# A change to a kernel

A Trainium2 kernel in Tile. Each change is traced through the code before it is run; then its result is given, and at the end why.

## The reference

~~~python
import math
import jax, jax.numpy as jnp
from jax import lax
import numpy as np
D_MODEL = 1024
BATCH = 1
SEQ = 4096
DEPTH = 1
D_MIX = D_MODEL
D_POOL = D_MIX // 2
D_CONV = D_MIX - D_POOL
POOL_WINDOWS = (2, 4, 8, 16)
N_POOL_GROUPS = len(POOL_WINDOWS)
POOL_GROUP_W = D_POOL // N_POOL_GROUPS
CONV_WIDTH = 31
N_CONV_GROUPS = 8
LN_EPS = 1e-5
DEEPNORM_ALPHA = (2.0 * DEPTH) ** 0.25
DEEPNORM_BETA = (8.0 * DEPTH) ** -0.25
IN_SPLITS = (D_POOL, D_POOL, 2 * D_CONV, D_CONV)
D_IN = sum(IN_SPLITS)
kernel_name = "hybrid_pool_conformer_conv_adaln_deepnorm"
def layer_norm(x, eps=LN_EPS):
    x32 = x.astype(jnp.float32)
    mu = jnp.mean(x32, axis=-1, keepdims=True)
    var = jnp.mean(jnp.square(x32 - mu), axis=-1, keepdims=True)
    return ((x32 - mu) * lax.rsqrt(var + eps)).astype(x.dtype)
def causal_multiscale_pool(u):
    b, s, _ = u.shape
    ug = u.reshape(b, s, N_POOL_GROUPS, POOL_GROUP_W).astype(jnp.float32)
    cs = jnp.cumsum(ug, axis=1)
    t = jnp.arange(1, s + 1, dtype=jnp.float32)
    outs = []
    for g, w in enumerate(POOL_WINDOWS):
        cg = cs[:, :, g]
        lagged = jnp.pad(cg[:, :-w], ((0, 0), (w, 0), (0, 0)))
        count = jnp.minimum(t, float(w))[:, None]
        outs.append((cg - lagged) / count)
    pooled = jnp.stack(outs, axis=2)
    return (pooled - ug).astype(u.dtype)
def causal_depthwise_conv(v, w_dw, b_dw):
    y = lax.conv_general_dilated(
        v, w_dw,
        window_strides=(1,),
        padding=[(CONV_WIDTH - 1, 0)],
        dimension_numbers=("NWC", "WIO", "NWC"),
        feature_group_count=v.shape[-1],
    )
    return y + b_dw
def setup_inputs(seed: int = 0) -> dict:
    key = jax.random.key(seed)
    ks = jax.random.split(key, 20)
    f32 = jnp.float32
    nrm = lambda k, shape, s: (jax.random.normal(k, shape, f32) * s)
    inputs = {
        "x": nrm(ks[0], (BATCH, SEQ, D_MODEL), 1.0),
        "c": nrm(ks[1], (BATCH, D_MODEL), 1.0),
        "w_ada": nrm(ks[2], (D_MODEL, 3 * D_MODEL), 0.5 * D_MODEL ** -0.5),
        "b_ada": nrm(ks[3], (3 * D_MODEL,), 0.01),
        "w_in": nrm(ks[4], (D_MODEL, D_IN), D_MODEL ** -0.5),
        "b_in": nrm(ks[5], (D_IN,), 0.01),
        "w_pool": nrm(ks[6], (N_POOL_GROUPS, POOL_GROUP_W, POOL_GROUP_W), DEEPNORM_BETA * POOL_GROUP_W ** -0.5),
        "b_pool": nrm(ks[7], (N_POOL_GROUPS, POOL_GROUP_W), 0.01),
        "ls_pool": 1.0 + nrm(ks[8], (D_POOL,), 0.02),
        "w_dw": nrm(ks[9], (CONV_WIDTH, 1, D_CONV), CONV_WIDTH ** -0.5),
        "b_dw": nrm(ks[10], (D_CONV,), 0.01),
        "ln_conv_g": 1.0 + nrm(ks[11], (D_CONV,), 0.02),
        "ln_conv_b": nrm(ks[12], (D_CONV,), 0.01),
        "w_pw": nrm(ks[13], (D_CONV, D_CONV), DEEPNORM_BETA * D_CONV ** -0.5),
        "b_pw": nrm(ks[14], (D_CONV,), 0.01),
        "w_out": nrm(ks[15], (D_MIX, D_MODEL), DEEPNORM_BETA * D_MIX ** -0.5),
        "b_out": nrm(ks[16], (D_MODEL,), 0.01),
        "ln_post_g": 1.0 + nrm(ks[17], (D_MODEL,), 0.02),
        "ln_post_b": nrm(ks[18], (D_MODEL,), 0.01),
    }
    return inputs
def reference(x, c, w_ada, b_ada, w_in, b_in, w_pool, b_pool, ls_pool, w_dw, b_dw,
              ln_conv_g, ln_conv_b, w_pw, b_pw, w_out, b_out, ln_post_g, ln_post_b):
    for _ in range(DEPTH):
        mod = jax.nn.silu(c) @ w_ada + b_ada
        shift, scale, gate = jnp.split(mod, 3, axis=-1)
        h = layer_norm(x) * (1.0 + scale[:, None, :]) + shift[:, None, :]
        proj = h @ w_in + b_in
        o1 = IN_SPLITS[0]
        o2 = o1 + IN_SPLITS[1]
        o3 = o2 + IN_SPLITS[2]
        u_a, z_a, glu_b, z_b = proj[..., :o1], proj[..., o1:o2], proj[..., o2:o3], proj[..., o3:]
        pooled = causal_multiscale_pool(u_a)
        y_a = jnp.einsum("bsgc,gcd->bsgd", pooled, w_pool) + b_pool
        y_a = y_a.reshape(y_a.shape[0], y_a.shape[1], D_POOL) * ls_pool * jax.nn.silu(z_a)
        v = glu_b[..., :D_CONV] * jax.nn.sigmoid(glu_b[..., D_CONV:])
        v = causal_depthwise_conv(v, w_dw, b_dw)
        v = jax.nn.silu(layer_norm(v) * ln_conv_g + ln_conv_b)
        y_b = (v @ w_pw + b_pw) * jax.nn.silu(z_b)
        y = jnp.concatenate([y_a, y_b], axis=-1) @ w_out + b_out
        x = layer_norm(DEEPNORM_ALPHA * x + gate[:, None, :] * y) * ln_post_g + ln_post_b
    return x
_first_inputs = setup_inputs
def setup_inputs(seed=0):
    import zlib
    import numpy as np
    out = dict(_first_inputs(seed))
    spreads = {}
    factors = {'b_ada': 8.0,
     'b_in': 8.0,
     'b_pool': 8.0,
     'ls_pool': 8.0,
     'b_dw': 8.0,
     'ln_conv_g': 8.0,
     'ln_conv_b': 8.0,
     'b_pw': 8.0,
     'b_out': 8.0,
     'ln_post_g': 2.875,
     'ln_post_b': 5.805}
    for name, (base, spread) in spreads.items():
        noise = np.random.default_rng([zlib.crc32(name.encode()), seed]).standard_normal(out[name].shape)
        drawn = base * np.exp(spread * noise) if base else spread * noise
        out[name] = __import__('jax').numpy.asarray(drawn.astype(out[name].dtype))
    for name, factor in factors.items():
        out[name] = (out[name] * factor).astype(out[name].dtype)
    return out
_narrow_inputs = setup_inputs
def setup_inputs(seed=0):
    out = dict(_narrow_inputs(seed))
    wider = {'ls_pool': 10.66,
     'ln_conv_g': 12.0,
     'ln_conv_b': 12.0,
     'b_pw': 12.0,
     'b_out': 3.46,
     'ln_post_g': 3.25,
     'ln_post_b': 3.23}
    for name, times in wider.items():
        mean = out[name].mean()
        out[name] = (mean + times * (out[name] - mean)).astype(out[name].dtype)
    return out
_drawn_inputs = setup_inputs
def setup_inputs(seed=0):
    import zlib
    import numpy as np
    out = dict(_drawn_inputs(seed))
    spreads = {}
    factors = {}
    for name, (base, spread) in spreads.items():
        noise = np.random.default_rng([zlib.crc32(name.encode()), seed]).standard_normal(out[name].shape)
        drawn = base * np.exp(spread * noise) if base else spread * noise
        out[name] = __import__('jax').numpy.asarray(drawn.astype(out[name].dtype))
    for name, factor in factors.items():
        out[name] = (out[name] * factor).astype(out[name].dtype)
    return out
~~~

## The kernel

This version passes the check below. Parts that the changes do not touch are left out, as marked.

~~~python
import math
from contextlib import ExitStack
import concourse.bass as bass
import concourse.tile as tile
from concourse import mybir
from concourse.masks import make_identity
from concourse._compat import with_exitstack
F32 = mybir.dt.float32
F32R = mybir.dt.float32r
BF16 = mybir.dt.bfloat16
AF = mybir.ActivationFunctionType
ALU = mybir.AluOpType
PSUM = bass.MemoryType.PSUM
DRAM = bass.MemoryType.DRAM
P = 128
S = 4096
D = 1024
DH = 512
T = 512
NSB = S // T
TT = T // P
# ... lines 22 to 42 stand in the diff
    wp = pool("wp")
    xp = pool("xp")
    st = pool("st")
    psa = pool("psa", space=PSUM)
    dr = pool("dr", space=DRAM)
    s2 = pool("s2")
    ident = cst.tile([P, P], F32, name="ident")
    make_identity(nc, ident)
    ones = cst.tile([P, P], F32, name="ones")
# ... lines 52 to 62 stand in the diff
    def acc_bank(name):
        return psa.tile([P, 512], F32, tag="acc", bufs=4, name=name)
    def tp_bank(name):
        return psa.tile([P, 512], F32, tag="tpb", bufs=2, name=name)
    def s2_bank(name):
        return psa.tile([P, 512], F32, tag="s2b", bufs=2, name=name)
    def after(inst, other, sync=False):
# ... lines 70 to 83 stand in the diff
                       ("ls", ls_pool, 4), ("b_dw", b_dw, 4), ("lncg", ln_conv_g, 4),
                       ("lncb", ln_conv_b, 4), ("b_pw", b_pw, 4)):
        view = src if nm == "b_pool" else src.rearrange("(r p) -> r p", p=P)
        nc.scalar.dma_start(vrows[r0 : r0 + n, :], view)
        col[nm] = r0
        r0 += n
    NV = r0
    vps = tp_bank("vps")
# ... lines 92 to 103 stand in the diff
        for kt in range(KT):
            wt = wraw(f"wag_{kt}")
            nc.sync.dma_start(wt, w_ada[kt * P : (kt + 1) * P, 2 * D : 3 * D])
            if kt == 0:
                nc.vector.tensor_scalar(acc, wt, sc[:, 0:1], None, op0=ALU.mult)
            else:
                nc.vector.scalar_tensor_tensor(acc, wt, sc[:, kt : kt + 1], acc, op0=ALU.mult, op1=ALU.add)
    def wada_block(b):
        tiles = []
        for q in range(4):
            if b == 0:
                wt = wp.tile([P, 2, 2, 2 * P], F32, tag=("whi", "wlo")[q % 2], bufs=10, name=f"wa{b}_{q}")
# ... lines 116 to 122 stand in the diff
                                        part * D + b * 256 : part * D + (b + 1) * 256].rearrange(
                                            "(k p) n -> p k n", p=P))
# ... lines 125 to 131 stand in the diff
            if kt == 0:
                nc.vector.tensor_scalar(acc, src, sc[:, 0:1], None, op0=ALU.mult)
            else:
                last = nc.vector.scalar_tensor_tensor(acc, src, sc[:, kt : kt + 1], acc,
                                                      op0=ALU.mult, op1=ALU.add)
        ps = tp_bank(f"mod{b}")
        for i in range(2):
            for j in range(2):
                nc.tensor.matmul(ps[:, 2 * i + j : 2 * i + j + 1], acc[:, 1 - i, j * P : (j + 1) * P],
                                 ones[:, 0:1], start=True, stop=True)
        k0 = 2 * b
        nc.vector.scalar_tensor_tensor(s1[:, k0 : k0 + 2], ps[:, 0:2], 1.0, vec("b_ada", 8 + k0, 2),
                                       op0=ALU.add, op1=ALU.add)
        nc.vector.tensor_tensor(shc[:, k0 : k0 + 2], ps[:, 2:4], vec("b_ada", k0, 2), op=ALU.add)
        nc.vector.tensor_scalar(shn[:, k0 : k0 + 2], shc[:, k0 : k0 + 2], -1.0, None, op0=ALU.mult)
        return last
    def split(hi, lo, src, eng=nc.vector):
        nc.scalar.copy(hi, src)
        eng.tensor_tensor(lo, src, hi.bitcast(F32), op=ALU.subtract)
    def wslot(name):
        return (wp.tile([P, D], F32R, tag="whi", bufs=10, name=f"{name}h"),
                wp.tile([P, D], F32R, tag="wlo", bufs=10, name=f"{name}l"))
    def wraw(name):
# ... lines 155 to 161 stand in the diff
                          w_in[:, n0 * P : (n0 + 1) * P].rearrange("(k p) n -> p k n", p=P))
        return raw
    def win_chunk(n0, eng=nc.vector):
        raw = load_win(n0)
        hi, lo = wslot(f"w{n0}")
        split(hi, lo, raw, eng)
        return hi, lo
    def rstd_from(ve, rs, nmean):
        nc.gpsimd.tensor_tensor(rs[:, 0:1], ve, mhalf[:, 0:1], op=ALU.pow)
        nc.vector.tensor_tensor(rs[:, 1:2], nmean, rs[:, 0:1], op=ALU.mult)
    def stats_dve(src, n, pre, i):
        nh = n // 512
        bs = st.tile([P, nh, 6], F32, tag=f"{pre}bs", bufs=4, name=f"{pre}bs{i}")
        for h in range(nh):
            nc.vector.bn_stats(bs[:, h, :], src[:, h * 512 : (h + 1) * 512])
        mv = st.tile([P, 2], F32, tag=f"{pre}mv", bufs=4, name=f"{pre}mv{i}")
        nc.vector.bn_aggr(mv, bs)
        ve = st.tile([P, 2], F32, tag=f"{pre}ve", bufs=4, name=f"{pre}ve{i}")
        nc.vector.tensor_scalar(ve[:, 0:1], mv[:, 1:2], EPS, None, op0=ALU.add)
        nc.vector.tensor_scalar(ve[:, 1:2], mv[:, 0:1], -1.0, None, op0=ALU.mult)
        rs = st.tile([P, 2], F32, tag=f"{pre}rs", bufs=4, name=f"{pre}rs{i}")
        rstd_from(ve[:, 0:1], rs, ve[:, 1:2])
        return rs
# ... lines 185 to 194 stand in the diff
    shc = cst.tile([P, KT], F32, name="shc")
    shn = cst.tile([P, KT], F32, name="shn")
    gate_bc = cst.tile([P, D], F32, tag="gate", name="gate_bc")
    gbo = cst.tile([P, D], F32, name="gbo")
    bpl = cst.tile([P, MC], F32, name="bpl")
    bu = cst.tile([P, MC], F32, name="bu")
    W = {}
    ph_ctx = ExitStack()
# ... lines 203 to 226 stand in the diff
    def norm_T(sb, bc, k):
        z = ph.tile([P, 2, T], F32, tag="tm", bufs=5, name=f"xk{sb}_{k}")
        nc.sync.dma_start(z, x_t[k * P : (k + 2) * P, sb * T : (sb + 1) * T].rearrange("(k p) s -> p k s", p=P))
        nc.vector.tensor_tensor(z, z, bc[:, 0:1, :].to_broadcast([P, 2, T]), op=ALU.add)
        for j in range(2):
            nc.vector.scalar_tensor_tensor(z[:, j, :], z[:, j, :], s1[:, k + j : k + j + 1], bc[:, 1, :],
                                           op0=ALU.mult, op1=ALU.mult)
        return [z[:, 0, :], z[:, 1, :]]
    def mod_xT(sb, zs, k0):
        xT = []
        for j, z in enumerate(zs):
            k = k0 + j
            h2 = x2_tile(f"x2_{sb}_{k}")
            nc.scalar.activation(h2[:, 0, :], z, AF.Identity, bias=shc[:, k : k + 1])
            nc.vector.scalar_tensor_tensor(h2[:, 1, :], z, shc[:, k : k + 1], h2[:, 0, :].bitcast(F32),
                                           op0=ALU.add, op1=ALU.subtract)
            nc.sync.dma_start(xD[k][sb], h2.bitcast(F32))
            xT.append((h2[:, 0, :], h2[:, 1, :]))
        return xT
    def x2_tile(name):
        return xp.tile([P, 2, T], F32R, tag="x2", bufs=12, name=name)
    def make_xT(sb, tiles, ks):
        xT = []
        for k in ks:
            pb = tp_bank(f"xt{sb}_{k}")
            for t in range(TT):
                transpose(pb[:, t * P : (t + 1) * P], tiles[t][:, k * P : (k + 1) * P])
            h2 = x2_tile(f"x2_{sb}_{k}")
            nc.scalar.activation(h2[:, 0, :], pb, AF.Identity, bias=shc[:, k : k + 1], scale=s1[:, k : k + 1])
            hs = ph.tile([P, T], F32, tag="sg", bufs=2, name=f"hs{sb}_{k}")
# ... lines 257 to 264 stand in the diff
        xT = []
        for k in range(KT):
            h2 = x2_tile(f"x2r_{sb}_{k}")
            nc.gpsimd.dma_start(h2, xD[k][sb].bitcast(F32R))
            xT.append((h2[:, 0, :], h2[:, 1, :]))
        return xT
    def mm3(ps, W, kt, X, first, last):
        a = kt * P
        wh, wl = W[0][:, a : a + P], W[1][:, a : a + P]
        nc.tensor.matmul(ps, wh, X[0], start=first, stop=False)
        nc.tensor.matmul(ps, wh, X[1], start=False, stop=False)
        nc.tensor.matmul(ps, wl, X[0], start=False, stop=last)
    def inproj(xT, Ws, name, bank=acc_bank):
# ... lines 278 to 282 left out
    def fold_u(g, wpl):
# ... lines 284 to 286 left out
        for hb in range(2):
            pb = s2_bank(f"fv{g}_{hb}")
# ... lines 289 to 294 left out
        pb = s2_bank(f"bu{g}")
        nc.tensor.matmul(pb[:, 0:1], wpl[:, g, :], vec("b_in", g), start=True, stop=True)
        nc.scalar.copy(bu[:, g : g + 1], pb[:, 0:1])
    def u_chunk(g):
        raw = wraw(f"wru{g}")
        nc.sync.dma_start(raw, uD[g])
        hi, lo = wslot(f"wu{g}")
        split(hi, lo, raw)
        return hi, lo
    xt_next = [load_x(t) for t in range(TT)]
    for t in range(TT):
        rs = stats_dve(xt_next[t], D, "x", t)
        nc.scalar.activation(xt_next[t], xt_next[t], AF.Identity, bias=rs[:, 1:2], scale=rs[:, 0:1])
# ... lines 308 to 312 left out
    xT = []
    for b in range(4):
        if b < 3:
            wad.append(wada_block(b + 1))
            load_pair(1 + b)
        last = mod_block(b, wad[b])
        xT += make_xT(0, xt_next, range(2 * b, 2 * b + 2))
    for m in range(2):
        W[16 + m] = win_chunk(16 + m, nc.gpsimd)
    for k in range(KT):
        for i in range(2):
# ... lines 324 to 345 stand in the diff
            sg = ph.tile([P, T], F32, tag="sg", bufs=2, name=f"sg{sb}_{m}")
# ... lines 347 to 366 stand in the diff
            nc.sync.dma_start(wpl, w_pool.rearrange("g c d -> c g d"))
            nc.sync.dma_start(lsb[:, :DH], ls_pool.partition_broadcast(P))
            nc.vector.tensor_tensor(wpl, wpl, lsb[:, :DH].rearrange("p (g d) -> p g d", g=MC), op=ALU.mult)
            nc.vector.tensor_tensor(bpl, vec("b_pool", 0, 4), vec("ls", 0, 4), op=ALU.mult)
            for g in range(MC):
                fold_u(g, wpl)
        if sb == 1:
            mod_gate(gbo)
            gb = wraw("gb")
            nc.sync.dma_start(gb, b_ada[2 * D : 3 * D].partition_broadcast(P))
            for h in range(2):
                sl = slice(h * 512, (h + 1) * 512)
                gp = tp_bank(f"gp{h}")
                nc.tensor.matmul(gp, ones, gbo[:, sl], start=True, stop=True)
                nc.vector.tensor_tensor(gate_bc[:, sl], gp, gb[:, sl], op=ALU.add)
# ... lines 382 to 387 stand in the diff
        W[4 + g] = win_chunk(4 + g)
        W[g] = u_chunk(g)
    for n0 in (18, 19):
        W[n0] = win_chunk(n0)
    uh = [None] * MC
    for sb in range(NSB):
        xT = reload_xT(sb)
        for g, w in enumerate(WINDOWS):
            (pz,) = inproj(xT, (W[4 + g],), f"p2z_{sb}_{g}")
# ... lines 397 to 490 stand in the diff
        raw = wraw(f"pwr{q}")
        nc.sync.dma_start(raw.rearrange("p (k n) -> p k n", k=2),
                          w_pw[q * 256 : (q + 1) * 256, :].rearrange("(k p) n -> p k n", p=P))
        hi, lo = wslot(f"wpw{q}")
        split(hi, lo, raw)
        Wpw.append((hi, lo))
    def prep(sb):
# ... lines 498 to 514 stand in the diff
            pb = tp_bank(f"pw{sb}_{m}")
            for k in range(MC):
                a = (k % 2) * DH + m * P
                wh, wl = Wpw[k // 2][0][:, a : a + P], Wpw[k // 2][1][:, a : a + P]
# ... lines 519 to 534 stand in the diff
        for hs in ((0,), (1,)) if fin else ((0, 1),):
            for k in range(KT):
                yh, yl = ys[k][:, 0, t * P : (t + 1) * P], ys[k][:, 1, t * P : (t + 1) * P]
                for lhs, wi, last in ((yh, 0, False), (yh, 1, False), (yl, 0, k == KT - 1)):
                    for h in hs:
                        mm = nc.tensor.matmul(po[h], lhs, Wo[k][wi][:, h * 512 : (h + 1) * 512],
                                              start=(k == 0 and wi == 0 and lhs is yh), stop=last)
                if k == 0 and hs[0] == 0:
                    after(xg, mm)
# ... lines 544 to 554 left out
        else:
            sm = st.tile([P, 3], F32, tag="osm", bufs=4, name=f"osm{i}")
            for h, sl in enumerate(halves):
                nc.vector.scalar_tensor_tensor(r[:, sl], po[h], 1.0, r[:, sl], op0=ALU.mult, op1=ALU.add,
                                               accum_out=sm[:, h : h + 1])
            nc.vector.tensor_scalar(sm[:, 2:3], sm[:, 0:1], sm[:, 1:2], -1.0 / D, op0=ALU.add, op1=ALU.mult)
            jk = junk(f"ojk{i}")
            ss = st.tile([P, 1], F32, tag="oss", bufs=4, name=f"oss{i}")
            nc.scalar.activation(jk, r, AF.Square, bias=sm[:, 2:3], accum_out=ss)
            ve = st.tile([P, 1], F32, tag="ove", bufs=4, name=f"ove{i}")
            nc.vector.tensor_scalar(ve, ss, 1.0 / D, EPS, op0=ALU.mult, op1=ALU.add)
            mean, sub = sm[:, 2:3], ALU.add
            halves = [slice(0, D)]
        rs = st.tile([P, 1], F32, tag="ors", bufs=4, name=f"ors{i}")
        nc.gpsimd.tensor_tensor(rs, ve, mhalf[:, 0:1], op=ALU.pow)
# ... lines 570 to 583 stand in the diff
        raw = wraw(f"wor{k}")
        nc.sync.dma_start(raw, w_out[k * P : (k + 1) * P, :])
        nc.vector.tensor_tensor(raw, raw, gate_bc, op=ALU.mult)
        hi, lo = wslot(f"wo{k}")
        split(hi, lo, raw)
        Wo.append((hi, lo))
    g_bc = cst.tile([P, D], F32, tag="gate", name="g_bc")
    nc.sync.dma_start(g_bc, ln_post_g.partition_broadcast(P))
    b_bc = ph.tile([P, D], F32, name="b_bc", bufs=1)
    nc.sync.dma_start(b_bc, ln_post_b.partition_broadcast(P))
    for sb in range(NSB):
        vs, ys = stage[sb]
        pw_stage(sb, vs, ys)
        if sb + 1 < NSB:
# ... lines 598 to 611 stand in the diff
def kernel(**inputs):
    import numpy as _np
    import concourse.bacc as _bacc
    import concourse.tile as _tile
    from concourse import mybir as _mybir
    from concourse.bass_utils import run_bass_kernel_spmd as _run
# ... lines 618 to 624 stand in the diff
        arrays[f"in_{name}_dram"] = a
        args.append(nc.dram_tensor(f"in_{name}_dram", a.shape, _mybir.dt.from_np(a.dtype), kind="ExternalInput").ap())
    for i, (shape, dtype) in enumerate(_OUTS):
        dt = _mybir.dt.from_np(_np.dtype(dtype))
        args.append(nc.dram_tensor(f"out_{i}_dram", shape, dt, kind="ExternalOutput").ap())
    with _tile.TileContext(nc, schedule_with_timeline_sim=True) as tc:
# ... lines 631 to 634 left out
~~~

## The check

Each version is built for the chip and then run in the instruction-level simulator with its race detector on. The run must end, and the outputs must be finite and agree with the reference within bounds. A version can fail by a data race, a semaphore race, a deadlock, NaN or inf, wrong values, a read of memory that it has not written, or a refusal by the build. The simulator fills memory that was never written with NaN and refuses most reads of bytes that still belong to an earlier tile. Tile gives a tile its slot at its first write; tiles of one tag take their slots in the order in which the code first writes them, while other ready work may be reordered; a deadlock over slots is found when the kernel is built.

## Change 1, to the kernel above

~~~diff
--- before.py
+++ after.py
@@ -22,21 +22,24 @@
 KT = D // P
 MC = DH // P
 CW = 31
-HALO = CW - 1
+HQ = (CW - 1) // 2
+TH = T // 2
 WINDOWS = (2, 4, 8, 16)
-UH = 16
+UH = 8
 EPS = 1e-5
-BLOCKS = ((0, 1), (1, 2), (3, 2), (5, 2))
-LATE = 7
-LAG = -1
-LAID = (1, 2, 3, 4, 5, 6, 7)
+BLOCKS = ((0, 1), (1, 2), (3, 2), (5, 1))
+EARLY = 2
+PERSB = (1, 1, 1, 1, 1, 1, 0, 0)
 ALPHA = 2.0 ** 0.25
 @with_exitstack
 def tile_layer(ctx, tc, x, x_t, w_in_t, c, w_ada, b_ada, w_in, b_in, w_pool, b_pool, ls_pool, w_dw, b_dw,
                ln_conv_g, ln_conv_b, w_pw, b_pw, w_out, b_out, ln_post_g, ln_post_b, out):
     nc = tc.nc
-    xf = x.rearrange("b s d -> (b s) d")
-    of = out.rearrange("b s d -> (b s) d")
+    xv = x.rearrange("b (s i two) d -> (b s) two i d", i=TH, two=2)
+    ov = out.rearrange("b (s i two) d -> (b s) two i d", i=TH, two=2)
+    def tok(view, i):
+        sb, t = i // TT, i % TT
+        return view[sb, t // 2, (t % 2) * P : (t % 2 + 1) * P, :]
     def pool(name, bufs=1, **kw):
         return ctx.enter_context(tc.tile_pool(name=name, bufs=bufs, **kw))
     cst = pool("cst")
@@ -52,11 +55,11 @@
     nc.vector.memset(ones, 1.0)
     mhalf = cst.tile([P, 4], F32, name="mhalf")
     nc.vector.memset(mhalf, -0.5)
-    corr = cst.tile([P, 4, 16], F32, name="corr")
+    corr = cst.tile([P, 4, 2, UH], F32, name="corr")
     nc.gpsimd.memset(corr, 1.0)
     for g, w in enumerate(WINDOWS):
         for t in range(w - 1):
-            nc.gpsimd.memset(corr[:, g, t : t + 1], float(w) / (t + 1))
+            nc.gpsimd.memset(corr[:, g, t % 2, t // 2 : t // 2 + 1], float(w) / (t + 1))
     def transpose(out_ap, in_ap):
         n = in_ap.shape[0]
         return nc.tensor.transpose(out_ap, in_ap, ident[:n, :n])
@@ -70,14 +73,14 @@
         tc.add_manual_dep(inst.ins, other.ins.name,
                           mybir.DependencyInfo(mybir.DependencyClass.Sync if sync else mybir.DependencyClass.NoSync, mybir.DependencyReason.DATA),
                           reason="issue order")
-    crow = st.tile([P, P], F32, tag="rows", bufs=1, name="crow")
+    crow = s2.tile([P, P], F32, tag="cto", bufs=2, name="crow", padded_shape=[P, T])
     nc.sync.dma_start(crow[:8, :], c.rearrange("b (r p) -> (b r) p", p=P))
     cps = tp_bank("cps")
     transpose(cps[:, :8], crow[:8, :])
     sc = cst.tile([P, 8], F32, name="sc")
     nc.scalar.activation(sc, cps[:, :8], AF.Sigmoid)
     nc.vector.tensor_tensor(sc, sc, cps[:, :8], op=ALU.mult)
-    vrows = st.tile([P, P], F32, tag="rows2", bufs=1, name="vrows")
+    vrows = s2.tile([P, P], F32, tag="cto", bufs=2, name="vrows", padded_shape=[P, T])
     col = {}
     r0 = 0
     for nm, src, n in (("b_ada", b_ada, 24), ("b_in", b_in, 20), ("b_pool", b_pool, 4),
@@ -92,12 +95,16 @@
     transpose(vps[:, :NV], vrows[:NV, :])
     cols = cst.tile([P, NV], F32, name="cols")
     nc.vector.tensor_copy(cols, vps[:, :NV])
-    wrows = st.tile([P, P], F32, tag="rows", bufs=1, name="wrows")
+    wrows = s2.tile([P, P], F32, tag="cto", bufs=2, name="wrows", padded_shape=[P, T])
     nc.scalar.dma_start(wrows[: CW * MC, :], w_dw.rearrange("j o (m p) -> (j o m) p", p=P))
     wps = tp_bank("wps")
     transpose(wps[:, : CW * MC], wrows[: CW * MC, :])
     wdw = cst.tile([P, CW * MC], F32, name="wdw")
     nc.vector.tensor_copy(wdw, wps[:, : CW * MC])
+    wsum = cst.tile([P, HQ + 1, MC], F32, name="wsum")
+    wd3 = wdw.rearrange("p (j m) -> p j m", m=MC)
+    nc.vector.tensor_tensor(wsum[:, :HQ, :], wd3[:, 0 : CW - 1 : 2, :], wd3[:, 1:CW:2, :], op=ALU.add)
+    nc.vector.tensor_copy(wsum[:, HQ, :], wd3[:, CW - 1, :])
     def vec(nm, i=0, n=1):
         return cols[:, col[nm] + i : col[nm] + i + n]
     def mod_gate(acc):
@@ -116,7 +123,8 @@
             elif b == 1:
                 wt = xp.tile([P, 2, 2, 2 * P], F32, tag="x2", bufs=12, name=f"wa{b}_{q}")
             else:
-                wt = s2.tile([P, 2, 2, 2 * P], F32, tag="ca", bufs=6, name=f"wa{b}_{q}")
+                wt = s2.tile([P, 2, 2, 2 * P], F32, tag="ca", bufs=6, name=f"wa{b}_{q}",
+                             padded_shape=[P, 2, 2, HQ // 2 + 2 * P + 1])
             for part in range(2):
                 nc.sync.dma_start(wt[:, :, part, :],
                                   w_ada[q * 256 : (q + 1) * 256,
@@ -125,7 +133,7 @@
             tiles.append(wt)
         return tiles
     def mod_block(b, wts):
-        acc = s2.tile([P, 2, 2 * P], F32, tag="cn", bufs=4, name=f"macc_{b}")
+        acc = s2.tile([P, 2, 2 * P], F32, tag="bc", bufs=2, name=f"macc_{b}", padded_shape=[P, 2, DH])
         last = None
         for kt in range(KT):
             src = wts[kt // 2][:, kt % 2]
@@ -155,7 +163,7 @@
         return st.tile([P, D], F32, tag="wraw", bufs=2, name=name)
     def load_win(n0):
         if n0 in (9, 13):
-            raw = s2.tile([P, D], F32, tag="cv", bufs=2, name=f"wr{n0}", padded_shape=[P, HALO + 2 * T])
+            raw = s2.tile([P, D], F32, tag="cv", bufs=2, name=f"wr{n0}", padded_shape=[P, 2 * (HQ + T + 1)])
         else:
             raw = wraw(f"wr{n0}")
         nc.sync.dma_start(raw.rearrange("p (k n) -> p k n", k=KT),
@@ -185,10 +193,11 @@
     def junk(name):
         return ph.tile([P, D], BF16, tag="hs", bufs=2 if "x" in name else 1, name=name)
     xD = [[dr.tile([P, 2, T], F32, name=f"xD{k}_{sb}") for sb in range(NSB)] for k in range(KT)]
-    vD = [[dr.tile([P, T], F32, name=f"vD{m}_{sb}") for sb in range(NSB)] for m in range(MC)]
-    tD = [[dr.tile([P, T], F32, name=f"tD{m}_{sb}") for sb in range(NSB)] for m in range(MC)]
-    zD = [[dr.tile([P, T], F32, name=f"zD{m}_{sb}") for sb in range(NSB)] for m in range(MC)]
-    yD = [[dr.tile([P, T], F32, name=f"yD{m}_{sb}") for sb in range(NSB)] for m in range(MC)]
+    vD = [[dr.tile([P, 2, TH], F32, name=f"vD{m}_{sb}") for sb in range(NSB)] for m in range(MC)]
+    tD = [[dr.tile([P, 2, TH], F32, name=f"tD{m}_{sb}") for sb in range(NSB)] for m in range(MC)]
+    zD = [[dr.tile([P, 2, T], F32, name=f"zD{q}_{sb}") for sb in range(NSB)] for q in range(2)]
+    yD = [[dr.tile([P, 2, T], F32, name=f"yD{q}_{sb}") for sb in range(NSB)] for q in range(2)]
+    cD = [dr.tile([4 * TT, P], F32, name=f"cD{sb}") for sb in range(NSB)]
     rD = [dr.tile([8, P], F32, name=f"rD{sb}") for sb in range(NSB)]
     uD = [dr.tile([P, D], F32, name=f"uD{g}") for g in range(MC)]
     s1 = cst.tile([P, KT], F32, name="s1")
@@ -203,24 +212,28 @@
     ph = ph_ctx.enter_context(tc.tile_pool(name="ph1", bufs=1, reuse_waits="tile"))
     def load_x(i):
         xt = ph.tile([P, D], F32, tag="tm", bufs=5, name=f"x{i}")
-        nc.sync.dma_start(xt, xf[i * P : (i + 1) * P, :])
+        nc.sync.dma_start(xt, tok(xv, i))
         return xt
+    def col_stats(src, n, nmean, rstd, name):
+        sm = st.tile([P, 3], F32, tag="sm", bufs=4, name=f"sm{name}")
+        nc.scalar.activation(src, src, AF.Identity, accum_out=sm[:, 0:1])
+        nc.vector.tensor_scalar(nmean, sm[:, 0:1], -1.0 / n, None, op0=ALU.mult)
+        nc.scalar.activation(src, src, AF.Square, bias=nmean, accum_out=sm[:, 1:2])
+        nc.vector.tensor_scalar(sm[:, 2:3], sm[:, 1:2], 1.0 / n, EPS, op0=ALU.mult, op1=ALU.add)
+        nc.gpsimd.tensor_tensor(rstd, sm[:, 2:3], mhalf[:, 0:1], op=ALU.pow)
+    def to_rows(pb, cs, dst, name):
+        n = cs.shape[1]
+        transpose(pb[:n, :P], cs)
+        rows = st.tile([n, P], F32, tag="rows8", bufs=2, name=f"rows{name}", padded_shape=[4 * TT, P])
+        nc.scalar.copy(rows, pb[:n, :P])
+        nc.sync.dma_start(dst, rows)
     def row_stats(sb):
-        cs = st.tile([P, 8], F32, tag="xcs", bufs=2, name=f"xcs{sb}")
+        cs = st.tile([P, 8], F32, tag="cs", bufs=2, name=f"xcs{sb}")
         for t in range(TT):
             i = sb * TT + t
             xt = load_x(i)
-            sm = st.tile([P, 3], F32, tag="xsm", bufs=4, name=f"xsm{i}")
-            nc.scalar.activation(xt, xt, AF.Identity, accum_out=sm[:, 0:1])
-            nc.vector.tensor_scalar(cs[:, t : t + 1], sm[:, 0:1], -1.0 / D, None, op0=ALU.mult)
-            nc.scalar.activation(xt, xt, AF.Square, bias=cs[:, t : t + 1], accum_out=sm[:, 1:2])
-            nc.vector.tensor_scalar(sm[:, 2:3], sm[:, 1:2], 1.0 / D, EPS, op0=ALU.mult, op1=ALU.add)
-            nc.gpsimd.tensor_tensor(cs[:, 4 + t : 5 + t], sm[:, 2:3], mhalf[:, 0:1], op=ALU.pow)
-        pb = tp_bank(f"xcp{sb}")
-        transpose(pb[:8, :P], cs)
-        rows = st.tile([8, P], F32, tag="xrows", bufs=2, name=f"xrows{sb}")
-        nc.scalar.copy(rows, pb[:8, :P])
-        nc.sync.dma_start(rD[sb], rows)
+            col_stats(xt, D, cs[:, t : t + 1], cs[:, 4 + t : 5 + t], f"x{i}")
+        to_rows(tp_bank(f"xcp{sb}"), cs, rD[sb], f"x{sb}")
         bc = ph.tile([P, 2, T], F32, tag="tm", bufs=5, name=f"xbc{sb}")
         nc.sync.dma_start(bc, rD[sb].rearrange("(a t) p -> a (t p)", a=2).partition_broadcast(P))
         return bc
@@ -257,8 +270,6 @@
             nc.scalar.activation(hs, h2[:, 0, :].bitcast(F32), AF.Identity, bias=shn[:, k : k + 1])
             nc.vector.scalar_tensor_tensor(h2[:, 1, :], pb, s1[:, k : k + 1], hs,
                                            op0=ALU.mult, op1=ALU.subtract)
-            if sb > 0:
-                nc.sync.dma_start(xD[k][sb], h2.bitcast(F32))
             xT.append((h2[:, 0, :], h2[:, 1, :]))
         return xT
     def reload_xT(sb):
@@ -324,22 +335,8 @@
             after(nc.sync.dma_start(xD[k][0][:, i, :], xT[k][i].bitcast(F32)), last, True)
     for sb in range(NSB):
         if sb + 1 < NSB:
-            laid = sb + 1 in LAID
-            if laid:
-                bc = row_stats(sb + 1)
-                zs = norm_T(sb + 1, bc, 0) + norm_T(sb + 1, bc, 2)
-            else:
-                xt_next = [load_x((sb + 1) * TT + t) for t in range(TT)]
-                for t in range(TT):
-                    i = (sb + 1) * TT + t
-                    sm = st.tile([P, 6], F32, tag="xsm", bufs=4, name=f"xsm{i}")
-                    jk = [ph.tile([P, D], BF16, tag="v", bufs=2, name=f"xj{i}_{q}") for q in range(2)]
-                    nc.scalar.activation(jk[0], xt_next[t], AF.Identity, accum_out=sm[:, 0:1])
-                    nc.vector.tensor_scalar(sm[:, 1:2], sm[:, 0:1], -1.0 / D, None, op0=ALU.mult)
-                    nc.scalar.activation(jk[1], xt_next[t], AF.Square, bias=sm[:, 1:2], accum_out=sm[:, 2:3])
-                    nc.vector.tensor_scalar(sm[:, 3:4], sm[:, 2:3], 1.0 / D, EPS, op0=ALU.mult, op1=ALU.add)
-                    rstd_from(sm[:, 3:4], sm[:, 4:6], sm[:, 1:2])
-                    nc.scalar.activation(xt_next[t], xt_next[t], AF.Identity, bias=sm[:, 5:6], scale=sm[:, 4:5])
+            bc = row_stats(sb + 1)
+            zs = norm_T(sb + 1, bc, 0) + norm_T(sb + 1, bc, 2)
         for m in range(MC):
             pa, pg = inproj(xT, (W[8 + m], W[12 + m]), f"p1_{sb}_{m}",
                             s2_bank if sb == 0 and m == 2 else acc_bank)
@@ -347,20 +344,17 @@
             nc.scalar.activation(sg, pg, AF.Sigmoid, bias=vec("b_in", 12 + m))
             v = ph.tile([P, T], F32, tag="v", bufs=2, name=f"v{sb}_{m}")
             nc.vector.scalar_tensor_tensor(v, pa, vec("b_in", 8 + m), sg, op0=ALU.add, op1=ALU.mult)
-            nc.sync.dma_start(vD[m][sb], v)
+            nc.sync.dma_start(vD[m][sb].rearrange("p two i -> p (two i)"), v)
         if sb + 1 < NSB:
-            if laid:
-                xT_next = mod_xT(sb + 1, zs, 0)
-                zs = norm_T(sb + 1, bc, 4) + norm_T(sb + 1, bc, 6)
-            else:
-                xT_next = make_xT(sb + 1, xt_next, range(4))
+            xT_next = mod_xT(sb + 1, zs, 0)
+            zs = norm_T(sb + 1, bc, 4) + norm_T(sb + 1, bc, 6)
         for m in range(2):
             (pz,) = inproj(xT, (W[16 + m],), f"p1z_{sb}_{m}")
             sg = ph.tile([P, T], F32, tag="sg", bufs=2, name=f"sgz{sb}_{m}")
             nc.scalar.activation(sg, pz, AF.Silu, bias=vec("b_in", 16 + m))
-            nc.sync.dma_start(zD[m][sb], sg)
+            nc.sync.dma_start(zD[0][sb][:, m, :], sg)
         if sb + 1 < NSB:
-            xT = xT_next + (mod_xT(sb + 1, zs, 4) if laid else make_xT(sb + 1, xt_next, range(4, KT)))
+            xT = xT_next + mod_xT(sb + 1, zs, 4)
         if sb == 0:
             wpl = s2.tile([P, MC, P], F32, tag="cto", bufs=2, name="wpl")
             lsb = wraw("lsb")
@@ -382,6 +376,7 @@
             nc.sync.dma_start(gbo, b_out.partition_broadcast(P))
             nc.vector.tensor_tensor(gbo, gbo, gate_bc, op=ALU.mult)
     ph_ctx.close()
+    lt = pool("lt", reuse_waits="tile")
     ph_ctx = ExitStack()
     ph = ph_ctx.enter_context(tc.tile_pool(name="ph2", bufs=1, reuse_waits="tile"))
     for g in range(MC):
@@ -397,94 +392,132 @@
             sz = ph.tile([P, T], F32, tag="sz", bufs=3, name=f"sz{sb}_{g}")
             nc.scalar.activation(sz, pz, AF.Silu, bias=vec("b_in", 4 + g))
             (pu,) = inproj(xT, (W[g],), f"p2u_{sb}_{g}")
-            u = ph.tile([P, UH + T], F32, tag="u", bufs=3, name=f"u{sb}_{g}")
+            u = ph.tile([P, 2, UH + TH], F32, tag="u", bufs=3, name=f"u{sb}_{g}")
             if sb == 0:
-                nc.vector.memset(u[:, :UH], 0.0)
+                nc.vector.memset(u[:, :, :UH], 0.0)
             else:
-                nc.scalar.copy(u[:, :UH], uh[g])
-            nc.scalar.activation(u[:, UH:], pu, AF.Identity, bias=bu[:, g : g + 1])
+                nc.scalar.copy(u[:, :, :UH], uh[g])
+            nc.scalar.activation(u[:, :, UH:], pu.rearrange("p (two i) -> p two i", two=2), AF.Identity,
+                                 bias=bu[:, g : g + 1])
             if sb + 1 < NSB:
-                uh[g] = st.tile([P, UH], F32, tag=f"uh{g}", bufs=2, name=f"uh{sb}_{g}")
-                nc.scalar.copy(uh[g], u[:, T:])
-            cur, d = u, 1
-            while d < w:
-                nx = ph.tile([P, UH + T], F32, tag="us", bufs=2, name=f"us{sb}_{g}_{d}")
-                lo = UH - w + 2 * d
-                nc.vector.tensor_tensor(nx[:, lo:], cur[:, lo:], cur[:, lo - d : UH + T - d], op=ALU.add)
-                cur, d = nx, 2 * d
+                uh[g] = st.tile([P, 2, UH], F32, tag=f"uh{g}", bufs=2, name=f"uh{sb}_{g}")
+                nc.scalar.copy(uh[g], u[:, :, TH:])
+            los = [UH]
+            while 2 ** len(los) < w:
+                los.insert(0, los[0] - w // 2 ** (len(los) + 1))
+            cur = u
+            for e, lo in enumerate(los):
+                nx = ph.tile([P, 2, UH + TH], F32, tag="us", bufs=2, name=f"us{sb}_{g}_{e}")
+                if e == 0:
+                    nc.vector.tensor_tensor(nx[:, 0, lo:], u[:, 0, lo:], u[:, 1, lo - 1 : UH + TH - 1], op=ALU.add)
+                    nc.vector.tensor_tensor(nx[:, 1, lo:], u[:, 1, lo:], u[:, 0, lo:], op=ALU.add)
+                else:
+                    d = 2 ** (e - 1)
+                    nc.vector.tensor_tensor(nx[:, :, lo:], cur[:, :, lo:], cur[:, :, lo - d : UH + TH - d],
+                                            op=ALU.add)
+                cur = nx
             if sb == 0:
-                nc.vector.tensor_tensor(cur[:, UH : UH + 16], cur[:, UH : UH + 16], corr[:, g, :], op=ALU.mult)
+                nc.vector.tensor_tensor(cur[:, :, UH : 2 * UH], cur[:, :, UH : 2 * UH], corr[:, g], op=ALU.mult)
             p = ph.tile([P, T], F32, tag="pp", bufs=2, name=f"pp{sb}_{g}")
-            nc.vector.scalar_tensor_tensor(p, cur[:, UH:], 1.0 / w, u[:, UH:], op0=ALU.mult, op1=ALU.subtract)
+            nc.vector.scalar_tensor_tensor(p.rearrange("p (two i) -> p two i", two=2), cur[:, :, UH:], 1.0 / w,
+                                           u[:, :, UH:], op0=ALU.mult, op1=ALU.subtract)
             nc.vector.scalar_tensor_tensor(p, p, bpl[:, g : g + 1], sz, op0=ALU.add, op1=ALU.mult)
-            nc.sync.dma_start(yD[g][sb], p)
+            nc.sync.dma_start(yD[g // 2][sb][:, g % 2, :], p)
         for m in range(2, 4):
             (pz,) = inproj(xT, (W[16 + m],), f"p2b_{sb}_{m}")
             sz = ph.tile([P, T], F32, tag="sz", bufs=3, name=f"szb{sb}_{m}")
             nc.scalar.activation(sz, pz, AF.Silu, bias=vec("b_in", 16 + m))
-            nc.sync.dma_start(zD[m][sb], sz)
+            nc.sync.dma_start(zD[1][sb][:, m - 2, :], sz)
     ph_ctx.close()
-    def conv(b, m, s0, n, v, a):
-        N = n * T
+    def conv(m, s0, n, v, tmp, a):
+        N = n * TH
         if s0 == 0:
-            nc.vector.memset(v[:, :HALO], 0.0)
+            nc.vector.memset(v[:, :, :HQ], 0.0)
         else:
-            nc.sync.dma_start(v[:, :HALO], vD[m][s0 - 1][:, T - HALO :])
+            nc.sync.dma_start(v[:, :, :HQ], vD[m][s0 - 1][:, :, TH - HQ :])
         for i in range(n):
-            nc.sync.dma_start(v[:, HALO + i * T : HALO + (i + 1) * T], vD[m][s0 + i])
-        taps = [nc.vector.tensor_scalar(a, v[:, 0:N], wdw[:, m : m + 1], vec("b_dw", m),
-                                        op0=ALU.mult, op1=ALU.add)]
-        for j in range(1, CW):
-            taps.append(nc.vector.scalar_tensor_tensor(a, v[:, j : j + N], wdw[:, j * MC + m : j * MC + m + 1], a,
-                                                       op0=ALU.mult, op1=ALU.add))
-        return a, taps
-    def conv_ln(b, s0, n, ac, taps, cn_tile, cto_tile):
-        for i in range(n):
-            ns = []
-            for t in range(TT):
-                q = i * TT + t
-                pb = s2_bank(f"cl{b}_{q}")
-                for m in range(MC):
-                    ins = transpose(pb[:, m * P : (m + 1) * P], ac[m][:, q * P : (q + 1) * P])
-                    if m == 0 and taps is not None and LAG >= 0:
-                        after(ins, taps[min(CW - 1, LAG + q)])
-                nt = cn_tile(b, q)
-                sm = st.tile([P, 6], F32, tag="csm", bufs=4, name=f"csm{b}_{q}")
-                nc.scalar.activation(nt, pb, AF.Identity, accum_out=sm[:, 0:1])
-                nc.vector.tensor_scalar(sm[:, 1:2], sm[:, 0:1], -1.0 / DH, None, op0=ALU.mult)
-                nc.scalar.activation(nt, pb, AF.Square, bias=sm[:, 1:2], accum_out=sm[:, 2:3])
-                nc.vector.tensor_scalar(sm[:, 3:4], sm[:, 2:3], 1.0 / DH, EPS, op0=ALU.mult, op1=ALU.add)
-                rstd_from(sm[:, 3:4], sm[:, 4:6], sm[:, 1:2])
-                nc.scalar.activation(nt, pb, AF.Identity, bias=sm[:, 5:6], scale=sm[:, 4:5])
-                ns.append(nt)
+            nc.sync.dma_start(v[:, :, HQ + i * TH : HQ + (i + 1) * TH], vD[m][s0 + i])
+        nc.vector.memset(v[:, 0, HQ + N : HQ + N + 1], 0.0)
+        ev, od = v[:, 0, :], v[:, 1, :]
+        sm, fe = tmp[:, : N + HQ], tmp[:, N + HQ : 2 * N + HQ + 1]
+        fo, fs = a[:, 0, :], a[:, 1, :]
+        nc.vector.tensor_tensor(sm, od[:, : N + HQ], ev[:, 1 : N + HQ + 1], op=ALU.add)
+        def tap(dst, src, wt, first):
+            if first:
+                nc.vector.tensor_scalar(dst, src, wt, None, op0=ALU.mult)
+            else:
+                nc.vector.scalar_tensor_tensor(dst, src, wt, dst, op0=ALU.mult, op1=ALU.add)
+        for q in range(HQ + 1):
+            tap(fe, ev[:, q : q + N + 1], wd3[:, 2 * q, m : m + 1], q == 0)
+            if q < HQ:
+                tap(fo, od[:, q : q + N], wd3[:, 2 * q + 1, m : m + 1], q == 0)
+            tap(fs, sm[:, q : q + N], wsum[:, q, m : m + 1], q == 0)
+        bias = vec("b_dw", m)
+        nc.vector.scalar_tensor_tensor(fs, fs, bias, fe[:, 1:], op0=ALU.add, op1=ALU.subtract)
+        nc.vector.tensor_tensor(fs, fs, fo, op=ALU.subtract)
+        nc.vector.scalar_tensor_tensor(fo, fe[:, :N], bias, fo, op0=ALU.add, op1=ALU.add)
+    def conv_ln(s0, n, ac):
+        nq = n * TT
+        cs = st.tile([P, 2 * nq], F32, tag="ccs", bufs=2, name=f"ccs{s0}", padded_shape=[P, 4 * TT])
+        for q in range(nq):
+            pb = s2_bank(f"cl{s0}_{q}")
             for m in range(MC):
-                pb = s2_bank(f"ct{b}_{i}_{m}")
-                for t in range(TT):
-                    ins = transpose(pb[:, t * P : (t + 1) * P], ns[t][:, m * P : (m + 1) * P])
-                    if t == 0 and taps is not None and LAG >= 0:
-                        after(ins, taps[min(CW - 1, LAG + 4 * i + 8)])
-                to = cto_tile(f"cto{b}_{i}_{m}")
-                nc.scalar.activation(to, pb, AF.Identity, bias=vec("lncb", m), scale=vec("lncg", m))
-                nc.sync.dma_start(tD[m][s0 + i], to)
-    def cn_s2(b, q):
-        return s2.tile([P, DH], F32, tag="cn", bufs=4, name=f"cn{b}_{q}")
-    def cto_s2(name):
-        return s2.tile([P, T], F32, tag="cto", bufs=2, name=name)
+                transpose(pb[:, m * P : (m + 1) * P], ac[m][:, q * P : (q + 1) * P])
+            col_stats(pb, DH, cs[:, q : q + 1], cs[:, nq + q : nq + q + 1], f"c{s0}_{q}")
+        bcs = []
+        to_rows(s2_bank(f"ccp{s0}"), cs, cD[s0][: 2 * nq, :], f"c{s0}")
+        for j in range(2):
+            if s0 < 6:
+                bc = s2.tile([P, n * T], F32, tag="bc", bufs=2, name=f"cbc{s0}_{j}", padded_shape=[P, D])
+            else:
+                bc = wraw(f"cbc{s0}_{j}")[:, :T]
+            nc.sync.dma_start(bc, cD[s0][j * nq : (j + 1) * nq, :].rearrange("q p -> (q p)").partition_broadcast(P))
+            bcs.append(bc)
+        for m in range(MC):
+            nc.vector.tensor_tensor(ac[m], ac[m], bcs[0], op=ALU.add)
+            nc.vector.scalar_tensor_tensor(ac[m], ac[m], vec("lncg", m), bcs[1], op0=ALU.mult, op1=ALU.mult)
+            for i in range(n):
+                nc.sync.dma_start(tD[m][s0 + i], ac[m].rearrange("p (two i) -> p two i", two=2)[:, :, i * TH : (i + 1) * TH])
     pend = None
-    for b, (s0, n) in enumerate(BLOCKS):
+    for s0, n in BLOCKS:
         ac = []
         for m in range(MC):
-            v = s2.tile([P, HALO + n * T], F32, tag="cv", bufs=2, name=f"cv{b}_{m}",
-                        padded_shape=[P, HALO + 2 * T])
-            a = s2.tile([P, n * T], F32, tag="ca", bufs=6, name=f"ca{b}_{m}", padded_shape=[P, D])
-            a, taps = conv(b, m, s0, n, v, a)
+            v = s2.tile([P, 2, HQ + n * TH + 1], F32, tag="cv", bufs=2, name=f"cv{s0}_{m}",
+                        padded_shape=[P, 2, HQ + T + 1])
+            a = s2.tile([P, n * T], F32, tag="ca", bufs=6, name=f"ca{s0}_{m}", padded_shape=[P, 2 * (HQ + T + 1)])
+            tmp = s2.tile([P, 2 * n * TH + HQ + 1], F32, tag="ca", bufs=6, name=f"cx{s0}_{m}",
+                          padded_shape=[P, 2 * (HQ + T + 1)])
+            conv(m, s0, n, v, tmp, a.rearrange("p (two i) -> p two i", two=2))
             ac.append(a)
             if m == 0 and pend is not None:
                 with tc.high_priority():
-                    conv_ln(b - 1, *BLOCKS[b - 1], pend, taps, cn_s2, cto_s2)
-        pend = ac
+                    conv_ln(*pend)
+        pend = (s0, n, ac)
     with tc.high_priority():
-        conv_ln(len(BLOCKS) - 1, *BLOCKS[-1], pend, None, cn_s2, cto_s2)
+        conv_ln(*pend)
+    def late_unit(sb, m, acs):
+        if m % 2 == 0:
+            shape, padded = [P, 2 * T], [P, 2 * (HQ + T + 1)]
+            if sb == 6:
+                pair = lt.tile(shape, F32, tag="la", bufs=2, name=f"la{sb}_{m}")
+            else:
+                pair = s2.tile(shape, F32, tag="cv", bufs=2, name=f"la{sb}_{m}", padded_shape=padded)
+            acs += [pair[:, :T], pair[:, T:]]
+        if sb == 6:
+            v = s2.tile([P, 2 * (HQ + TH + 1)], F32, tag="cv", bufs=2, name=f"lv{sb}_{m}",
+                        padded_shape=[P, 2 * (HQ + T + 1)])
+            tmp = s2.tile([P, 2 * TH + HQ + 1], F32, tag="ca", bufs=6, name=f"lx{sb}_{m}",
+                          padded_shape=[P, 2 * (HQ + T + 1)])
+        else:
+            v = wraw(f"lv{sb}_{m}")[:, : 2 * (HQ + TH + 1)]
+            tmp = wraw(f"lx{sb}_{m}")[:, : 2 * TH + HQ + 1]
+        conv(m, sb, 1, v.rearrange("p (two i) -> p two i", two=2), tmp,
+             acs[m].rearrange("p (two i) -> p two i", two=2))
+    late = {6: [], 7: []}
+    units = [(sb, m) for sb in (6, 7) for m in range(MC)]
+    for _ in range(EARLY):
+        sb, m = units.pop(0)
+        late_unit(sb, m, late[sb])
     ph = pool("ph3", reuse_waits="tile")
     Wpw = []
     for q in range(2):
@@ -498,17 +531,18 @@
         vs, ys = [], []
         for m in range(MC):
             tt_ = s2.tile([P, T], F32, tag="cto", bufs=2, name=f"t{sb}_{m}")
-            nc.sync.dma_start(tt_, tD[m][sb])
-            nc.scalar.activation(tt_, tt_, AF.Silu)
-            h2 = s2.tile([P, 2, T], F32R, tag="ca", bufs=6, name=f"vp{sb}_{m}")
+            nc.sync.dma_start(tt_, tD[m][sb].rearrange("p two i -> p (two i)"))
+            nc.scalar.activation(tt_, tt_, AF.Silu, bias=vec("lncb", m))
+            h2 = s2.tile([P, 2, T], F32R, tag="ca", bufs=6, name=f"vp{sb}_{m}", padded_shape=[P, 2, HQ + T + 1])
             split(h2[:, 0, :], h2[:, 1, :], tt_)
             vs.append(h2)
-        for m in range(MC):
-            ya = s2.tile([P, T], F32, tag="cn", bufs=4, name=f"ya{sb}_{m}")
-            nc.sync.dma_start(ya, yD[m][sb])
-            h2 = x2_tile(f"ya{sb}_{m}")
-            split(h2[:, 0, :], h2[:, 1, :], ya)
-            ys.append(h2)
+        for q in range(2):
+            ya = s2.tile([P, 2, T], F32, tag="bc", bufs=2, name=f"ya{sb}_{q}")
+            nc.sync.dma_start(ya, yD[q][sb])
+            for j in range(2):
+                h2 = x2_tile(f"ya{sb}_{2 * q + j}")
+                split(h2[:, 0, :], h2[:, 1, :], ya[:, j, :])
+                ys.append(h2)
         return vs, ys
     def pw_stage(sb, vs, ys):
         for m in range(MC):
@@ -519,16 +553,18 @@
                 nc.tensor.matmul(pb, wh, vs[k][:, 0, :], start=(k == 0), stop=False)
                 nc.tensor.matmul(pb, wh, vs[k][:, 1, :], start=False, stop=False)
                 nc.tensor.matmul(pb, wl, vs[k][:, 0, :], start=False, stop=(k == MC - 1))
-            z = s2.tile([P, T], F32, tag="cn", bufs=4, name=f"z{sb}_{m}")
-            nc.sync.dma_start(z, zD[m][sb])
+            if m % 2 == 0:
+                zp = s2.tile([P, 2, T], F32, tag="bc", bufs=2, name=f"z{sb}_{m}")
+                nc.sync.dma_start(zp, zD[m // 2][sb])
+            z = zp[:, m % 2, :]
             nc.vector.scalar_tensor_tensor(z, pb, vec("b_pw", m), z, op0=ALU.add, op1=ALU.mult)
             h2 = x2_tile(f"yb{sb}_{m}")
             split(h2[:, 0, :], h2[:, 1, :], z)
             ys.append(h2)
     def out_tile(sb, t, ys):
         i = sb * TT + t
-        r = ph.tile([P, D], F32, tag="r", bufs=4, name=f"r{i}")
-        nc.sync.dma_start(r, xf[i * P : (i + 1) * P, :])
+        r = ph.tile([P, D], F32, tag="r", bufs=3, name=f"r{i}")
+        nc.sync.dma_start(r, tok(xv, i))
         xg = nc.vector.scalar_tensor_tensor(r, r, ALPHA, gbo, op0=ALU.mult, op1=ALU.add)
         po = [acc_bank(f"po{i}_{h}") for h in range(2)]
         fin = i == NSB * TT - 1
@@ -570,14 +606,7 @@
         for sl in halves:
             nc.vector.scalar_tensor_tensor(r[:, sl], r[:, sl], mean, g_bc[:, sl], op0=sub, op1=ALU.mult)
             nc.vector.scalar_tensor_tensor(r[:, sl], r[:, sl], rs, b_bc[:, sl], op0=ALU.mult, op1=ALU.add)
-            nc.sync.dma_start(of[i * P : (i + 1) * P, sl], r[:, sl])
-    late, cns = [], []
-    def cn_late(b, q):
-        if q % 2 == 0:
-            cns.append(wraw(f"cn{b}_{q}"))
-        return cns[-1][:, (q % 2) * DH : (q % 2 + 1) * DH]
-    def cto_late(name):
-        return s2.tile([P, T], F32, tag="cto", bufs=2, name=name)
+            nc.sync.dma_start(tok(ov, i)[:, sl], r[:, sl])
     stage = {0: prep(0)}
     Wo = []
     for k in range(KT):
@@ -598,14 +627,12 @@
             stage[sb + 1] = prep(sb + 1)
         for t in range(TT):
             out_tile(sb, t, ys)
-        if sb < MC:
-            if sb % 2 == 0:
-                pair = s2.tile([P, 2, T], F32, tag="cv", bufs=2, name=f"la{sb}", padded_shape=[P, 2, 527])
-            v = wraw(f"lv{sb}")[:, : HALO + T]
-            conv("l", sb, LATE, 1, v, pair[:, sb % 2])
-            late.append(pair[:, sb % 2])
-        if sb == MC:
-            conv_ln("l", LATE, 1, late, None, cn_late, cto_late)
+        for _ in range(PERSB[sb]):
+            if units:
+                q, m = units.pop(0)
+                late_unit(q, m, late[q])
+                if m == MC - 1:
+                    conv_ln(q, 1, late[q])
 _INS = ['x', 'x_t', 'w_in_t', 'c', 'w_ada', 'b_ada', 'w_in', 'b_in', 'w_pool', 'b_pool', 'ls_pool', 'w_dw', 'b_dw',
         'ln_conv_g', 'ln_conv_b', 'w_pw', 'b_pw', 'w_out', 'b_out', 'ln_post_g', 'ln_post_b']
 _OUTS = [((1, 4096, 1024), 'float32')]
@@ -618,7 +645,7 @@
     nc = _bacc.Bacc("TRN2", target_bir_lowering=False, num_devices=1, dynamic_dma_scratch_size=1024)
     arrays, args = {}, []
     laid = dict(inputs)
-    laid["x_t"] = inputs["x"][0].T
+    laid["x_t"] = inputs["x"].reshape(8, 256, 2, 1024).transpose(3, 0, 2, 1).reshape(1024, 4096)
     laid["w_in_t"] = inputs["w_in"][:, :512].T
     for name in _INS:
         a = _np.ascontiguousarray(laid[name])
~~~

### Trace

1. Hunks in order.
- Constants: `HQ`=15, `TH`=256, `UH`=8, `BLOCKS` now covers sb 0..5, with `EARLY` and `PERSB`; `xv`, `ov`, `tok` give even/odd token views.
- `corr` becomes [P,4,2,8]; `crow`, `vrows`, `wrows` move to tag `cto`; `wsum` is new.
- `ca`, `cv`, `bc` paddings; tag `cn` is gone.
- DRAM tiles `vD`, `tD`, `zD`, `yD` are reshaped and `cD` is new; `col_stats` and `to_rows` are new.
- The phase 1 loop always uses `row_stats`; the pool `lt` is new; the phase 2 window sums are split by parity.
- `conv` becomes a fast two-phase FIR, `conv_ln` normalises in transposed layout, `late_unit` is new.
- `prep`, `pw_stage`, `out_tile` (`r` bufs 3) and the late loop change; the host permutes `x_t`.

2. Token order. `x.reshape(8,256,2,1024).transpose(3,0,2,1)` puts token 512sb+2i+two at column 512sb+256two+i. `tok` for t=0..3 takes `view[sb, t//2, (t%2)*P ...]`: t=1 is even tokens with i 128..255, column 128 on; t=3 is odd, column 384 on. Rows and columns agree. Input, residual and output all use `tok`, so the permutation is undone at the store.

3. Window sums. Is every `lo` deep enough? w=2 gives los [8]; w=4 gives [7,8]; w=8 gives [5,6,8]; w=16 gives [1,2,4,8]. For w=16: e=0 writes from 1 and reads `u[:,1,0:263]`; e=1 (d=1) writes from 2, reads from 1; e=2 (d=2) writes from 4, reads from 2; e=3 (d=4) writes from 8, reads from 4. Each read starts exactly where the previous tile was written. Even outputs add O[i-1], odd outputs add E[i], which is the pair sum; later shifts of 1, 2, 4 pairs are 2, 4, 8 tokens. `uh[g]` copies `u[:, :, 256:264]`, the last eight of each parity. `corr` reaches t=14, index (0,7), inside 8. Closed.

4. Convolution algebra. With E and O the parities, the even output is sum w[2q]E[i-15+q] + w[2q+1]O[i-15+q]; the odd one is sum w[2q]O[i-15+q] + w[2q+1]E[i-14+q]. `sm[k]`=O[k]+E[k+1], so `fs` under `wsum` equals the odd output plus H0·E shifted by one plus H1·O. Subtracting `fe[:, 1:]` and `fo` leaves the odd output; `fe[:, :N]`+`fo` is the even one, and bias enters each once. `fs` reads `fo` before `fo` is overwritten.

5. Does the unknown E[N] leak? `nc.vector.memset(v[:, 0, HQ + N : HQ + N + 1], 0.0)` writes it. It enters only at q=15, as w[30]·0 in `fe[N]` and in `fs` through `wsum[:, HQ]`=w[30]; both terms agree, so they cancel. The odd row's last column is unwritten: reads are `od[:, : N+HQ]` and `od[:, q:q+N]` with q ≤ 14, ending at N+14. It is never read.

6. Extents, n=2, N=512: `v` is [P,2,528]; `ev[:, 15:528]` has 513 elements, as `fe` does. `tmp` holds 527+513=1040, inside 1056. n=1: 271+257=528 in `tmp`; `v` is 544 floats, inside a 1024-float `wraw`. The halo `vD[m][s0-1][:, :, 241:]` is 15 per parity.

7. `conv_ln`. For n=2, nq=8: `cs` columns 0..7 hold -mean and 8..15 rstd, all written by eight `col_stats` calls before the transpose. `rows` is [16,P]; `cD[s0][j*8:(j+1)*8]` flattened gives q*128+p, the column index of `ac[m]`. Adding -mean, then times g and rstd, is right, and the beta moved to `bias=vec("lncb", m)` in `prep`'s Silu. The slice `[:, :, i*TH:(i+1)*TH]` gives each superblock its pair of parities.

8. Is ScalarE in place on `pb` legal? The bank is fp32, and the Trainium skill's PSUM page permits ScalarE reads and 4-byte writes there. The next transposes use another rotating bank, and Tile orders reuse. No GpSimd operand is PSUM: `pow` works on `sm` and `cs`.

9. Slots of `ca` (6). At block b, m=0, four old `a` plus `tmp` plus the new `a` make 6; `conv_ln(*pend)` then frees four. At m=3, four `a` plus one `tmp` make 5. After the blocks, two `lx` and four `vp` make 6. At sb=0 late, four `vp` plus one `lx` make 5. No cycle.

10. `cv` (2): the `lv6_*` tiles release after each conv; `la7_0` and `la7_2` then take both slots, and the superblock 7 inputs use `wraw`. `wraw` (2): `lv`+`lx` per unit, then two `cbc`. `la` in `lt` has two, for superblock 6. `bc` (2): two `cbc`, then two `ya`, then two `zp`, each finished before the next pair must exist. `x2`: eight `ys` plus four from `prep` make 12, as before. `cto` frees `crow` at its transpose before `wrows`.

11. Late timing. EARLY does (6,0) and (6,1); sb=0 and 1 do (6,2) and (6,3) with the norm; sb=2..5 do the four of 7 with the norm. `prep(6)` is called at sb=5 and `prep(7)` at sb=6, both after their `tD` writes in code. `zD[m // 2]` and `yD[g // 2]` are written as halves and read whole after both.

12. Space, in bytes. `wp` 81920 and `xp` 49152; `s2` = 25344+8448+8192+4096 = 46080; `cst` about 10752; `st` about 11200 from printed tags. Subtotal 199104. Phase 2 is 6336+4224+6144+4096 = 20800, plus `lt` 8192 = 28992, giving 228096. The partition is 229376, less a descriptor scratch, which `dynamic_dma_scratch_size=1024` sets; if that is per partition, about 228200 remain. The margin is about 100, and the final tile's left-out branch may add tags.

13. Growth resolves part of it. The same sum for the old code is 199104 (its `rows`/`rows2`, `csm` and smaller `ca` balance `wsum`, `ccs` and the larger `ca`) plus phase 1 at 28672 = 227776. So the peak rises by 320 if phase 1 was the old peak with only the printed tags; left-out lines may have added to phase 1. Phase 3 with `r` at 3 is 18432+8192 = 26624 from printed tags, below phase 2. Nothing printed crosses the limit, but the build is the narrowest point.

14. Weighing. The riskiest new access is the read of E[N] past the block, closed by the memset and the w[30] cancellation. Arithmetic, layouts and slot orders hold; the remaining doubt is a few hundred bytes of SBUF. The forecast is a pass, with a build refusal as the next possibility.

Verdict before the run: it passes the check (chance of passing: 77 in 100).

### Result

The version passed the check.

## Why change 1 passed

A near version produced NaN or inf:

~~~text
NonfiniteError: tD0_6_243 has 65536 nan elements, 100%
~~~

From that version to this one:

~~~diff
--- before.py
+++ after.py
@@ -29,6 +29,6 @@
 EPS = 1e-5
 BLOCKS = ((0, 1), (1, 2), (3, 2), (5, 1))
-EARLY = 4
-PERSB = (1, 1, 1, 1, 0, 0, 0, 0)
+EARLY = 2
+PERSB = (1, 1, 1, 1, 1, 1, 0, 0)
 ALPHA = 2.0 ** 0.25
 @with_exitstack
@@ -468,5 +468,8 @@
         to_rows(s2_bank(f"ccp{s0}"), cs, cD[s0][: 2 * nq, :], f"c{s0}")
         for j in range(2):
-            bc = s2.tile([P, n * T], F32, tag="bc", bufs=2, name=f"cbc{s0}_{j}", padded_shape=[P, D])
+            if s0 < 6:
+                bc = s2.tile([P, n * T], F32, tag="bc", bufs=2, name=f"cbc{s0}_{j}", padded_shape=[P, D])
+            else:
+                bc = wraw(f"cbc{s0}_{j}")[:, :T]
             nc.sync.dma_start(bc, cD[s0][j * nq : (j + 1) * nq, :].rearrange("q p -> (q p)").partition_broadcast(P))
             bcs.append(bc)
~~~

The easiest place to break is the schedule of late units. The `for _ in range(EARLY):` loop calls only `late_unit`; `conv_ln(q, 1, late[q])` appears only in the `PERSB` loop, under `if m == MC - 1`. So (6,3) must be popped there. With `EARLY = 2` it is popped at sb=1 and writes `tD[m][6]`; (7,3) follows at sb=5. `prep(6)` runs at sb=5 and `prep(7)` at sb=6, after those writes. Two early units plus six from `PERSB` make eight.

In the near version `EARLY = 4` popped all four superblock 6 units in the early loop. The remaining four were all of superblock 7, so `conv_ln` was never called for 6 and nothing wrote `tD[m][6]`. `prep(6)` then read it. `tD0_6` holds 128 x 2 x 256 = 65536 elements, exactly the count in the message, 100% NaN. The rule that unwritten memory is NaN comes from the stated check; the missing call comes from the code. The move of `cbc` to `wraw` for `s0 >= 6` is not separated by that run; its own effect is not run.

On a chip. No chip run of this version is shown, and a pass in the simulator leaves that open.

The trace in hindsight. The forecast was right. Step 11 decided it: it lists which units run where, places "(6,2) and (6,3) with the norm" at sb=0 and 1, and sets the writes before `prep(6)` and `prep(7)`. It did not say that the early loop has no `conv_ln`, which makes the value of `EARLY` critical, and step 14 named the E[N] read as riskiest instead. The sums of steps 12 and 13 recount as printed: 199104 + 28992 = 228096, and 320 above the old 227776. They rested on left-out lines and on the assumption that the scratch takes 1024 bytes per partition; the pass settles that the build fits, not the exact margin.

To carry over. When work is moved between a prologue loop and a later loop, check that the step which finishes a group, here `conv_ln` after unit `MC - 1`, is called in whichever loop pops that last unit, for the actual constants.
